# A change to a kernel

A Trainium2 kernel in raw Bass. Each change is traced through the code before it is run; then its result is given, and at the end why.

## The inputs

From the reference program:

~~~python
D_MODEL = 2048
BATCH = 1
SEQ = 256
DEPTH = 1
GRID_W = 64
WIN_R = 8
WIN_C = 16
ATTN_HEADS = 8
HEAD_DIM = 128
D_ATTN = ATTN_HEADS * HEAD_DIM
D_CONV = D_MODEL // 2
CONV_WIDTH = 31
CONV_PAD = CONV_WIDTH // 2
D_FF = -(-8 * D_MODEL // (3 * 256)) * 256
EPS = 1e-6
IN_SPLITS = [D_ATTN, D_ATTN, D_ATTN, D_CONV, D_CONV, D_MODEL, D_MODEL]
N_IN = sum(IN_SPLITS)
MIX_WIDTH = D_MODEL
DSWA_HEADS = (MIX_WIDTH // 2) // HEAD_DIM
DSWA_CONFIGS = ((128, 1), (512, 4), (2048, 16))
ROT_DIM = HEAD_DIM // 4
ROPE_THETA = 500000.0
MLA_HEADS = (MIX_WIDTH // 2) // HEAD_DIM
Q_LORA_RANK = 512
KV_LORA_RANK = 512
QK_NOPE_DIM = 128
QK_ROPE_DIM = 64
V_HEAD_DIM = 128
D_FF_2 = 4 * D_MODEL
Q_BLOCK = 128
NORM_EPS = 1e-6
NEG_INF = -1e30
A_WIDTH = DSWA_HEADS * HEAD_DIM
IN_SPLITS_2 = (A_WIDTH, 2 * A_WIDTH, 3 * A_WIDTH,
             3 * A_WIDTH + Q_LORA_RANK,
             3 * A_WIDTH + Q_LORA_RANK + KV_LORA_RANK)
_drawn_inputs = setup_inputs
def setup_inputs(seed=0):
    out = dict(first_inputs(seed))
    for name, value in second_inputs(seed + 1).items():
        if name != "x":
            out[name + "_2"] = value
    return out
def setup_inputs(seed=0):
    import zlib
    import numpy as np
    out = dict(_drawn_inputs(seed))
    spreads = {}
    factors = {'q_latent_norm_2': 5.379, 'kv_latent_norm_2': 2.881}
    for name, (base, spread) in spreads.items():
        noise = np.random.default_rng([zlib.crc32(name.encode()), seed]).standard_normal(out[name].shape)
        drawn = base * np.exp(spread * noise) if base else spread * noise
        out[name] = __import__('jax').numpy.asarray(drawn.astype(out[name].dtype))
    for name, factor in factors.items():
        out[name] = (out[name] * factor).astype(out[name].dtype)
    return out
~~~

## The kernel

This version passes the check below. Parts that the changes do not touch are left out, as marked.

~~~python
from contextlib import ExitStack
import concourse.bass as bass
from concourse import mybir
F32 = mybir.dt.float32
F32R = mybir.dt.float32r
I32 = mybir.dt.int32
ACT = mybir.ActivationFunctionType
ALU = mybir.AluOpType
AX_X = mybir.AxisListType.X
P = 128
T = 256
D = 2048
H = 8
DH = 128
# ... lines 15 to 19 left out
RANK = 512
ROPE_A = 32
ROPE_B = 64
EPS = 1e-6
N = 512
AHEAD = 4
# ... lines 26 to 33 stand in the diff
for _name, _pairs, _per in STAGES:
    C0[_name] = TOTAL
    TOTAL += _pairs * _per
# ... lines 37 to 44 stand in the diff
_sums = [("x", 8), ("out1", 8), ("h1", 8), ("down1", 8), ("h2", 8), ("latent", 4), ("out2", 8), ("h3", 8),
         ("down2", 8)]
SUMS = {n: sum(k for _, k in _sums[:i + 1]) for i, (n, _) in enumerate(_sums)}
ORDER = [2, 3, 0, 1]
# ... lines 49 to 54 stand in the diff
_c = 0
for _name, _n in GAINS:
    GC[_name] = _c
# ... lines 58 to 61 left out
def build(nc, a, out):
    ctx = ExitStack()
    def sb(name, shape, dt=F32, c=ctx):
        return c.enter_context(nc.sbuf_tensor(name, shape, dt))
    def sem(name):
        return ctx.enter_context(nc.semaphore(name))
# ... lines 68 to 70 left out
    xh = sb("xh", [P, 16, T], F32R)
    xl = sb("xl", [P, 16, T], F32R)
    st = sb("st", [P, 2, 2, N])
    sg = sb("sg", [P, 2, N])
    ident = sb("ident", [P, P])
    ones = sb("ones", [P, P])
    gcol = sb("gcol", [P, NGAIN])
# ... lines 78 to 84 stand in the diff
    qkv = sb("qkv", [P, 2, 3072], c=s1)
    cacc = sb("cacc", [P, 8, T], c=s1)
    oh = sb("oh", [P, 8, T], F32R, c=s1)
# ... lines 88 to 94 stand in the diff
    ost1 = sb("ost1", [P, 2, DH], c=s1)
    wdw = sb("wdw", [P, 8, 32], c=s1)
# ... lines 97 to 114 left out
    gpost = sb("gpost", [P, D])
# ... lines 116 to 119 left out
    s3 = ExitStack()
    aqkv = sb("aqkv", [P, 2, 3072], c=s3)
    uq = sb("uq", [P, 2, 1536], c=s3)
    ukv = sb("ukv", [P, 2, 2048], c=s3)
    lh = sb("lh", [P, 8, T], F32R, c=s3)
    ll = sb("ll", [P, 8, T], F32R, c=s3)
    kr = sb("kr", [P, 2, ROPE_B], c=s3)
# ... lines 127 to 138 stand in the diff
    ang = sb("ang", [P, 5, 2, 48], c=s3)
    posi = sb("posi", [P, 2], I32, c=s3)
# ... lines 141 to 148 left out
    psA = ctx.enter_context(nc.psum_tensor("psA", [P, 2, N], F32))
    psB = ctx.enter_context(nc.psum_tensor("psB", [P, 2, N], F32))
    psT = ctx.enter_context(nc.psum_tensor("psT", [P, 2, N], F32))
    ps6 = ctx.enter_context(nc.psum_tensor("ps6", [P, N], F32))
    ps7 = ctx.enter_context(nc.psum_tensor("ps7", [P, N], F32))
# ... lines 154 to 156 left out
    used = sem("used")
    a_free = sem("a_free")
    b_free = sem("b_free")
    tsrc = sem("tsrc")
# ... lines 161 to 172 left out
    gp_in = sem("gp_in")
# ... lines 174 to 177 left out
    acs = sem("acs")
    var_ok = sem("var_ok")
    sq_ok = sem("sq_ok")
    rs_ok = sem("rs_ok")
# ... lines 182 to 189 left out
    xn_ok = sem("xn_ok")
    sil_ok = sem("sil_ok")
# ... lines 192 to 198 stand in the diff
    sm_ok = sem("sm_ok")
    mx_ok = sem("mx_ok")
    ex_ok = sem("ex_ok")
    p_t = sem("p_t")
    p_e = sem("p_e")
    pv_ok = sem("pv_ok")
    ri_ok = sem("ri_ok")
    o_ok = sem("o_ok")
# ... lines 207 to 217 stand in the diff
    out_in = sem("out_in")
    vec = sem("vec")
# ... lines 220 to 224 left out
    w_gu, w_dn, w_in2 = (wview(a[n][0]) for n in ("w_gate_up", "w_down", "w_in_2"))
    w_uq, w_ukv, w_out2 = (wview(a[n][0]) for n in ("w_uq_2", "w_ukv_2", "w_out_2"))
# ... lines 227 to 231 left out
    def flat(v):
        return v.rearrange("p a b -> p (a b)")
    def backwards(v):
        step, count = v.ap[-1]
# ... lines 236 to 239 left out
    def _(sp):
        sp.dma_start(xin[:], x_v).then_inc(x_in, 16)
        sp.dma_start(ident[:], a["ident"]).then_inc(id_in, 16)
        def load(b, per, i, src):
            if not isinstance(i, int) or b + per * i >= 4:
                sp.wait_ge(lo_ready, i * per + (b - 3))
            sp.dma_start(raw[:, b % 4, :].rearrange("p (k n) -> p k n", k=2), src).then_inc(raw_in[b % 4], 16)
        def pair(name, per, i, wa, ca, wb, cb, step, k0=0, perm=None):
            b = C0[name] - per
            for half, (w, c) in enumerate(((wa, ca), (wb, cb))):
                for k in range(per // 2):
                    load(b + half * per // 2 + k, per, i,
                         w[k0 + (perm[k] if perm else k), :, :, bass.ds(i * step + (c - step), N) if step else slice(c, c + N)])
# ... lines 253 to 267 left out
        with sp.Fori(1, 3) as i:
            pair("down1", 44, i, w_dn, 0, w_dn, N, 1024)
        pair("latent", 16, 1, w_in2, 3072, w_in2, 3584, 0, perm=PERM)
# ... lines 271 to 284 stand in the diff
            with sp.Fori(1, 3) as i:
                pair(dn, 32, i, w_dn2, 0, w_dn2, N, 1024, k0=16 * half)
        for g in range(4):
            sp.wait_ge(tsrc, G0["end"] - 3 + g)
            sp.dma_start(out_v[:, :, N * g:N * g + N], hres[:, :, N * g:N * g + N]).then_inc(out_in, 16)
        sp.wait_ge(out_in, 64)
    @block.gpsimd
    def _(pool):
# ... lines 293 to 312 left out
        def head_bias(h):
            for r in range(4):
                src = bass.AP(rpb_tab.tensor, (15 * h + 7 - r) * 128, [[1, 64], [128, 4], [1, 64]])
                dst = bflip[64 * (r % 2):64 * (r % 2) + 64, r // 2, :].rearrange("p (i c) -> p i c", i=4)
                pool.dma_start(dst, src).then_inc(bias_in, 16)
            pool.wait_ge(bias_in, 64 * (h + 1))
            if h >= 1:
                pool.wait_ge(sm_ok, h)
            nc.gpsimd.tensor_tensor(bias[:].rearrange("p m (i c) -> p (m i) c", c=64),
                                    backwards(bflip[:].rearrange("p m (i c) -> p (m i) c", c=64)),
                                    maskq, ALU.add).then_inc(bias_ok, 1)
# ... lines 324 to 337 stand in the diff
        pool.wait_ge(tsrc, G0["f"] - 4)
        pool.dma_start(gpost[:], a["ffn_post_g"].partition_broadcast(P)).then_inc(gp_in, 16)
        pool.wait_ge(tsrc, G0["latent"] - 4)
        pool.dma_start(gpost[:], a["norm_attn_post_2"].partition_broadcast(P)).then_inc(gp_in, 16)
        pool.dma_start(masks[:, 0, :, :], a["log_count"].rearrange("(m p) k -> p m k", p=P)).then_inc(c2_in, 16)
        pool.dma_start(masks[:, 1, :, :], a["causal"].rearrange("(m p) k -> p m k", p=P)).then_inc(c2_in, 16)
        pool.dma_start(posi[:], a["positions_2"][0].rearrange("(m p) -> p m", p=P), allow_slow_non_contiguous=True).then_inc(c2_in, 16)
        pool.dma_start(invf[:], a["inv_freq"].partition_broadcast(P)).then_inc(c2_in, 16)
        def rope(x1, x2, f0, heads, r, step):
            n = heads * r
            for m in range(2):
# ... lines 349 to 356 left out
                nc.gpsimd.tensor_tensor(t[3], x1[:, m], sin, ALU.mult).then_inc(rot, 1)
                pool.wait_ge(rot, step[0] + 1)
                nc.gpsimd.tensor_tensor(x1[:, m], t[0], t[1], ALU.subtract)
                nc.gpsimd.tensor_tensor(x2[:, m], t[2], t[3], ALU.add).then_inc(rot, 1)
                step[0] += 2
        def heads_view(buf, c0, width, lo_, r):
            return buf[:, :, c0:c0 + H * width].rearrange("p m (h w) -> p m h w", w=width)[:, :, :, lo_:lo_ + r]
        step = [0]
# ... lines 365 to 389 stand in the diff
    def _(act):
        def split(b, per=0, it=0):
            if b >= TOTAL:
                return
            act.wait_ge(raw_in[b % 4], raw_value(b, per, it))
            if b >= 4:
                act.wait_ge(used, b + per * it - 3)
            nc.scalar.activation(hi[:, b % 4, :], raw[:, b % 4, :], ACT.Copy).then_inc(hi_ready, 1)
        sums = [0]
        def square(src, dst, k):
            if sums[0] >= 2:
                act.wait_ge(acs, sums[0] - 1)
            nc.scalar.activation(dst, src, ACT.Square, accum_out=k).then_inc(acs, 1)
            sums[0] += 1
        def group_hi(g, dst, gain=None, when=None):
            act.wait_ge(tdone, g + 1 if when is None else when)
            if gain is None:
                nc.scalar.activation(flat(dst), flat(psT[:]), ACT.Copy).then_inc(thi, 1)
                return
            for j in range(4):
                ins = nc.scalar.activation(dst[:, j, :], psT[:, j // 2, T * (j % 2):T * (j % 2) + T], ACT.Copy,
                                           scale=gcol[:, gain + j:gain + j + 1])
            ins.then_inc(thi, 1)
        roots = [0]
        def root(k):
            act.wait_ge(var_ok, roots[0] + 1)
            nc.scalar.activation(stat[:, k, 1, :], stat[:, k, 0, :], ACT.Sqrt).then_inc(sq_ok, 1)
            roots[0] += 1
        def rstd(k, m):
            return stat[:, k, 3, m:m + 1]
# ... lines 420 to 466 left out
        def qk_out(n, dst, busy):
            act.wait_ge(qk_t, n + 1)
            if busy is not None:
                act.wait_ge(sc_ok, busy)
# ... lines 471 to 488 stand in the diff
                n, s = 2 * j + c // 8, c % 8
                if s == 0:
                    qk_out(n, qkt1, n if n else None).then_inc(qk_e, 1)
# ... lines 492 to 497 left out
                if s == 7:
                    ps, free = (psA, a_free) if c < 8 else (psB, b_free)
# ... lines 500 to 510 left out
                if j == 2 and c == 13:
                    act.wait_ge(xn_ok, 1)
                    for t in range(8):
                        ins = nc.scalar.activation(cacc[:, t, :], cacc[:, t, :], ACT.Silu,
                                                   bias=gcol[:, GC["conv_ln_b"] + t:GC["conv_ln_b"] + t + 1],
                                                   scale=gcol[:, GC["conv_ln_g"] + t:GC["conv_ln_g"] + t + 1])
# ... lines 517 to 522 left out
        def merge_pair(it, first):
            b = C0["merge"]
            for c in range(8):
                if not first and c == 1:
                    group_hi(0, xh[:, bass.ds(it * 4 - 4, 4), :], when=it + G0["merged"])
                split(b + c + AHEAD, 8, it)
# ... lines 529 to 547 stand in the diff
                group_hi(g0 + i, xh[:, 4 * q:4 * q + 4, :], gain + 4 * q)
# ... lines 549 to 581 left out
        for c in range(6, 16):
            split(b + c + AHEAD)
        act.wait_ge(ang_ok, 1)
# ... lines 585 to 642 stand in the diff
            for c in range(start if first else 0, 16):
# ... lines 644 to 677 left out
    def _(v):
# ... lines 679 to 683 left out
        def split(b, per=0, it=0):
            if b >= TOTAL:
                return
            v.wait_ge(hi_ready, b + per * it + 1)
            nc.vector.tensor_tensor(lo[:, b % 4, :], raw[:, b % 4, :], hi[:, b % 4, :].bitcast(F32),
                                    ALU.subtract).then_inc(lo_ready, 1)
        def group_lo(g, dst_l, dst_h, gain=None, when=None):
# ... lines 691 to 702 left out
        def variance(k, width, parts, need):
            v.wait_ge(acs, need)
            link(nc.vector.tensor_reduce(stat[:, k, 1, :], ssq[:, k, :, 0:parts], AX_X, ALU.add))
            nc.vector.tensor_scalar(stat[:, k, 0, :], stat[:, k, 1, :], 1.0 / width, EPS, ALU.mult,
                                    ALU.add).then_inc(var_ok, 1)
# ... lines 708 to 713 left out
        def finish(k):
            v.wait_ge(sq_ok, roots[0] + 1)
            roots[0] += 1
            inverse_root(stat[:, k, 0, :], stat[:, k, 1, :], stat[:, k, 2, :], stat[:, k, 1, :],
                         stat[:, k, 3, :]).then_inc(rs_ok, 1)
            v.wait_ge(rs_ok, roots[0])
        def rstd(k, m):
            return stat[:, k, 3, m:m + 1]
# ... lines 722 to 773 left out
        def softmax(n, prob, scale, bias_, first=False):
            v.wait_ge(sc_ok, n + 1)
            if not first:
                v.wait_ge(p_t, n)
            nc.vector.scalar_tensor_tensor(out=flat(prob[:]), in0=ps7[:], scalar=scale, in1=bias_,
# ... lines 779 to 797 stand in the diff
                n, s = 2 * j + c // 8, c % 8
# ... lines 799 to 828 left out
        def merge_pair(it, first):
            b = C0["merge"]
            for c in range(8):
# ... lines 832 to 840 left out
                if c == 7:
# ... lines 842 to 850 left out
                    nc.vector.tensor_tensor(st[:, 0, :, :], st[:, 0, :, :], sg[:], ALU.add).then_inc(tsrc, 1)
                split(b + c + AHEAD, 8, it)
# ... lines 853 to 876 stand in the diff
            def low(i):
                q = ORDER[i]
                group_lo(g0 + i, xl[:, 4 * q:4 * q + 4, :], xh[:, 4 * q:4 * q + 4, :], gain + 4 * q)
            for i, q in enumerate(ORDER):
                if q >= 2:
                    ps = psA if q == 2 else psB
# ... lines 883 to 954 left out
        for c in range(6, 16):
            for half, ps in ((0, psA), (1, psB)):
                if c == 7 + 8 * half:
# ... lines 958 to 960 left out
                    ins.then_inc(tsrc, 1)
# ... lines 962 to 964 left out
        v.wait_ge(used, C0["krope"] + 1)
        for m in range(2):
            ins = nc.vector.tensor_scalar(kr[:, m, :], ps6[:, ROPE_B * m:ROPE_B * m + ROPE_B], rstd(4, m), None,
# ... lines 968 to 1002 stand in the diff
            for c in range(start if first else 0, 16):
# ... lines 1004 to 1049 left out
    def _(pe):
        def chunk(out_, x_h, x_l, kts, first, last, b, per=0, it=0):
            pe.wait_ge(lo_ready, b + per * it + 1)
            for i, k in enumerate(kts):
                w_h, w_l = hi[:, b % 4, N * i:N * i + N], lo[:, b % 4, N * i:N * i + N]
                for m in range(2):
                    s_h, s_l = x_h[:, k, P * m:P * m + P], x_l[:, k, P * m:P * m + P]
                    nc.tensor.matmul(out_[:, m, :], s_h, w_h, start=(first and i == 0), stop=False)
                    nc.tensor.matmul(out_[:, m, :], s_h, w_l, start=False, stop=False)
                    ins = nc.tensor.matmul(out_[:, m, :], s_l, w_h, start=False, stop=(last and i == 1))
            ins.then_inc(used, 1)
# ... lines 1061 to 1070 left out
        def pair(name, per, it, x_h, x_l, a_wait, b_wait, hook=None, perm=None, k0=0, start=None):
# ... lines 1072 to 1098 left out
        def pair_at(off, *args, **kw):
            C0["_"] = off
            pair("_", *args, **kw)
        pair_at(C0["conv_in"] + 16, 16, 0, xh, xl, (tsrc, 1), (b_free, 1), z_hook(4))
# ... lines 1103 to 1120 stand in the diff
                if rope_:
# ... lines 1122 to 1162 stand in the diff
                    pe.wait_ge(zeroed, 4)
                    for t in range(8):
# ... lines 1165 to 1167 left out
                if j == 2 and c == 5:
                    pe.wait_ge(csq_ok, 1)
                    for t in range(8):
                        ins = nc.tensor.matmul(psT[:, 1, 0:T], ones[:], csq[:, t, :], start=(t == 0),
# ... lines 1172 to 1178 stand in the diff
            for c in range(8):
                if c == 0:
                    pe.wait_ge(a_free, it + A0["merge"])
                if c == 4 and first:
                    pe.wait_ge(b_free, B0["merge"])
                x_h, x_l, ps = (oh, ol, psA) if c < 4 else (ch, cl, psB)
# ... lines 1185 to 1217 left out
        for m in range(2):
            for k in range(16):
                w_h, w_l = hi[:, s, ROPE_B * k:ROPE_B * k + ROPE_B], lo[:, s, ROPE_B * k:ROPE_B * k + ROPE_B]
                dst = ps6[:, ROPE_B * m:ROPE_B * m + ROPE_B]
# ... lines 1222 to 1224 left out
        ins.then_inc(used, 1)
        def lat_hook(c):
# ... lines 1227 to 1235 stand in the diff
            pe.wait_ge(free, f0 + i // 2)
            k0 = 0 if i < 3 else 4
            for c in range(2):
                chunk(ps, lh, ll, (k0 + 2 * c, k0 + 2 * c + 1), c == 0, c == 1, C0["up_lat"] + 2 * i + c)
        pe.wait_ge(rot, 4)
# ... lines 1241 to 1270 stand in the diff
                    if c == 1 and not first:
                        group_t(it * 2 + (G0[u] - 1), st[:, 1, :, :], when=it * 2 + (G0[u] - 4))
# ... lines 1273 to 1275 left out
            waits = (None, None) if half == 0 else ((a_free, A0[up]), (b_free, B0[up]))
            pair(up, 16, 0, xh, xl, *waits, up_hook(0, True), perm=PERM, start=post(G0["h3"]) if half == 0 else None)
# ... lines 1278 to 1320 left out
~~~

## The check

Each version is built for the chip and then run in the instruction-level simulator with its race detector on. The run must end, and the outputs must be finite and agree with the reference within bounds. A version can fail by a data race, a semaphore race, a deadlock, NaN or inf, wrong values, a read of memory that it has not written, or a refusal by the build. The simulator fills memory that was never written with NaN and refuses most reads of bytes that still belong to an earlier tile. The race detector takes semaphore waits and drains, with what follows from them, as order. Queue order serves between TensorE's matmuls and transposes, except in the row-tile case below; on another engine it does not order a compute instruction's write after an earlier compute instruction's read, whatever the distance. It also counts as data races, when nothing orders them, two engines on one PSUM bank and 32-partition quadrant, reads included; two matmuls from different row tiles of one tiling mode into one bank and quadrant; and two Pool instructions in which different Q7 cores both read or both write the same 16 partitions, the cores being counted from each operand's start partition. A wait on an engine's compute instruction covers its earlier compute instructions. Most reads of SBUF or PSUM bytes last written under another tensor's name are refused, padding included.

## Change 1, to the kernel above

~~~diff
--- before.py
+++ after.py
@@ -26,8 +26,8 @@
 SCALE_A = DH ** -0.5
 SCALE_B = (DH + ROPE_B) ** -0.5
 STAGES = [("conv_in", 2, 16), ("qkv", 3, 16), ("gates", 4, 16), ("merge", 4, 8), ("out1", 2, 16),
-          ("ff1", 11, 16), ("down1", 2, 44), ("latent", 1, 16), ("krope", 1, 1), ("aqkv", 3, 16),
-          ("up_lat", 7, 2), ("out2", 2, 16), ("up2a", 4, 16), ("down2a", 2, 32), ("up2b", 4, 16),
+          ("ff1", 11, 16), ("down1", 2, 44), ("latent", 1, 16), ("krope", 1, 1), ("aq", 1, 16),
+          ("up_lat", 7, 2), ("akv", 2, 16), ("out2", 2, 16), ("up2a", 4, 16), ("down2a", 2, 32), ("up2b", 4, 16),
           ("down2b", 2, 32)]
 C0 = {}
 TOTAL = 0
@@ -37,8 +37,8 @@
 A0, B0 = {}, {}
 _a = _b = 0
 for _name, _na, _nb in [("conv_in", 0, 2), ("qkv", 3, 3), ("gates", 4, 4), ("merge", 4, 0), ("out1", 1, 1),
-                        ("ff1", 11, 0), ("down1", 1, 1), ("latent", 0, 0), ("aqkv", 3, 3), ("up_lat", 4, 3),
-                        ("out2", 1, 1), ("up2a", 4, 4), ("down2a", 2, 2), ("up2b", 4, 4), ("down2b", 2, 2)]:
+                        ("ff1", 11, 0), ("down1", 1, 1), ("latent", 0, 0), ("aq", 1, 1), ("up_lat", 4, 3),
+                        ("akv", 2, 2), ("out2", 2, 2), ("up2a", 4, 4), ("down2a", 2, 2), ("up2b", 4, 4), ("down2b", 2, 2)]:
     A0[_name], B0[_name] = _a, _b
     _a += _na
     _b += _nb
@@ -49,6 +49,10 @@
 PERM = [2 * q + i for q in ORDER for i in range(2)]
 G0 = {"x": 0, "z": 4, "merged": 6, "h1": 10, "f": 14, "h2": 25, "latent": 29, "h3": 31, "u0": 35, "u1": 43,
       "end": 51}
+HEADS2 = [(8 + i, 3 * i) for i in range(H)] + [(16 + i, 26 + 2 * i) for i in range(H)]
+OUT2 = [(1, 0, 1), (1, 1, 1), (0, 0, 1), (0, 1, 1), (0, 0, 0), (0, 1, 0), (1, 0, 0), (1, 1, 0)]
+def head_steps(slot, offset):
+    return [n for n, first in HEADS2 if first + offset == slot]
 GAINS = [("mix_pre_g", 16), ("ffn_pre_g", 16), ("norm_attn_pre_2", 16), ("norm_mlp_pre_2", 16),
          ("q_latent_norm_2", 4), ("kv_latent_norm_2", 4), ("conv_ln_g", 8), ("conv_ln_b", 8), ("b_dw", 8)]
 GC = {}
@@ -78,7 +82,7 @@
     ssq = sb("ssq", [P, 10, 2, 4])
     stat = sb("stat", [P, 10, 4, 2])
     nmx = sb("nmx", [P, 2])
-    rsum = sb("rsum", [P, 2])
+    rsum = sb("rsum", [P, 2, 2])
     rinv = sb("rinv", [P, 2])
     s1 = ExitStack()
     gates = sb("gates", [P, 2, 4096], c=s1)
@@ -88,7 +92,6 @@
     ol = sb("ol", [P, 8, T], F32R, c=s1)
     bias = sb("bias", [P, 2, T], c=s1)
     bflip = sb("bflip", [P, 2, T], c=s1)
-    stage1 = sb("stage1", [P, 2, 2, DH], c=s1)
     qkt1 = sb("qkt1", [P, 2, T], c=s1)
     prob1 = sb("prob1", [P, 2, T], c=s1)
     pt1 = sb("pt1", [P, 2, T], c=s1)
@@ -127,12 +130,8 @@
     krt = sb("krt", [ROPE_B, T], c=s3)
     qrt = sb("qrt", [ROPE_B, T], c=s3)
     masks = sb("masks", [P, 2, 2, T], c=s3)
-    stage2 = sb("stage2", [P, 2, 2, DH], c=s3)
-    stager = sb("stager", [P, 2, ROPE_B], c=s3)
     qkt2 = sb("qkt2", [P, 2, T], c=s3)
-    s3a = ExitStack()
-    rtmp = sb("rtmp", [P, 4, 256], c=s3a)
-    s3a.close()
+    rtmp = sb("rtmp", [P, 4, 256], c=s3)
     prob2 = sb("prob2", [P, 2, T], c=s3)
     pt2 = sb("pt2", [P, 2, T], c=s3)
     ost2 = sb("ost2", [P, 2, DH], c=s3)
@@ -192,7 +191,6 @@
     ch_ok = sem("ch_ok")
     cl_ok = sem("cl_ok")
     bias_ok = sem("bias_ok")
-    staged = sem("staged")
     qk_t = sem("qk_t")
     qk_e = sem("qk_e")
     sc_ok = sem("sc_ok")
@@ -207,11 +205,9 @@
     o_t = sem("o_t")
     o_hi = sem("o_hi")
     o_lo = sem("o_lo")
-    kr_ok = sem("kr_ok")
     kr_e = sem("kr_e")
     kr_t = sem("kr_t")
     krt_ok = sem("krt_ok")
-    tab = sem("tab")
     ang_ok = sem("ang_ok")
     sin_ok = sem("sin_ok")
     rot = sem("rot")
@@ -271,14 +267,17 @@
         sp.wait_ge(lo_ready, C0["krope"] - 3)
         sp.dma_start(raw[:, C0["krope"] % 4, :].rearrange("p (k n) -> p k n", k=16), w_kr)\
             .then_inc(raw_in[C0["krope"] % 4], 16)
-        with sp.Fori(1, 4) as i:
-            pair("aqkv", 16, i, w_in2, 0, w_in2, N, 1024, perm=PERM)
+        pair("aq", 16, 1, w_in2, 0, w_in2, N, 0, perm=PERM)
         for i in range(7):
             w, c = (w_uq, N * i) if i < 3 else (w_ukv, N * (i - 3))
             for k in range(2):
                 load(C0["up_lat"] + 2 * i + k, 0, 0, w[k, :, :, c:c + N])
         with sp.Fori(1, 3) as i:
-            pair("out2", 16, i, w_out2, 0, w_out2, N, 1024)
+            pair("akv", 16, i, w_in2, 1024, w_in2, 1024 + N, 1024, perm=PERM)
+        for g, (j, bank, rows) in enumerate(OUT2):
+            c = 1024 * j + N * bank
+            for k in range(4):
+                load(C0["out2"] + 4 * g + k, 0, 0, w_out2[4 * rows + k, :, :, c:c + N])
         for half, (up, dn) in enumerate((("up2a", "down2a"), ("up2b", "down2b"))):
             with sp.Fori(1, 5) as i:
                 pair(up, 16, i, w_up2, 4096 * half, w_up2, 4096 * half + N, 1024, perm=PERM)
@@ -324,14 +323,6 @@
             pool.wait_ge(bias_ok, h + 1)
         for h in range(H):
             head_bias(h)
-            if h == 0:
-                pool.wait_ge(a_free, A0["gates"])
-                pool.wait_ge(b_free, B0["gates"])
-            if h >= 1:
-                pool.wait_ge(qk_t, h)
-            for i in range(2):
-                cp = nc.gpsimd.tensor_copy(stage1[:, i, :, :], qkv[:, :, 1024 * i + DH * h:1024 * i + DH * h + DH])
-            cp.then_inc(staged, 1)
         pool.wait_ge(tsrc, G0["h1"] - 4)
         pool.dma_start(hres[:], x_v).then_inc(hres_in, 16)
         pool.dma_start(gpost[:], a["mix_post_g"].partition_broadcast(P)).then_inc(gp_in, 16)
@@ -365,25 +356,15 @@
         pool.wait_ge(sin_ok, 2)
         pool.wait_ge(kr_e, 1)
         rope(kr[:, :, 0:32].unsqueeze(2), kr[:, :, 32:64].unsqueeze(2), 0, 1, 32, step)
-        pool.wait_ge(a_free, A0["aqkv"] + 2)
-        pool.wait_ge(b_free, B0["aqkv"] + 2)
-        for i in range(2):
-            rope(heads_view(aqkv, 1024 * i, DH, 0, 16), heads_view(aqkv, 1024 * i, DH, 16, 16), 32, H, 16, step)
+        pool.wait_ge(a_free, A0["aq"] + 1)
+        pool.wait_ge(b_free, B0["aq"] + 1)
+        rope(heads_view(aqkv, 0, DH, 0, 16), heads_view(aqkv, 0, DH, 16, 16), 32, H, 16, step)
         pool.wait_ge(a_free, A0["up_lat"] + 2)
         pool.wait_ge(b_free, B0["up_lat"] + 1)
         rope(heads_view(uq, 0, 192, 128, 32), heads_view(uq, 0, 192, 160, 32), 0, H, 32, step)
-        pool.wait_ge(rot, step[0])
-        with pool.Fori(0, 8) as it:
-            pool.wait_ge(qk_t, it + 8)
-            nc.gpsimd.tensor_copy(stage2[:, 0, :, :], aqkv[:, :, bass.ds(it * DH, DH)])
-            nc.gpsimd.tensor_copy(stage2[:, 1, :, :], aqkv[:, :, bass.ds(it * DH + 1024, DH)]).then_inc(staged, 1)
-        pool.wait_ge(a_free, A0["out2"])
-        pool.wait_ge(b_free, B0["out2"])
-        with pool.Fori(0, 8) as it:
-            pool.wait_ge(qk_t, it + 16)
-            nc.gpsimd.tensor_copy(stager[:], uq[:, :, bass.ds(it * 192 + 128, ROPE_B)])
-            nc.gpsimd.tensor_copy(stage2[:, 0, :, :], uq[:, :, bass.ds(it * 192, DH)])
-            nc.gpsimd.tensor_copy(stage2[:, 1, :, :], ukv[:, :, bass.ds(it * 256, DH)]).then_inc(staged, 1)
+        pool.wait_ge(a_free, A0["akv"] + 1)
+        pool.wait_ge(b_free, B0["akv"] + 1)
+        rope(heads_view(aqkv, 1024, DH, 0, 16), heads_view(aqkv, 1024, DH, 16, 16), 32, H, 16, step)
         pool.wait_ge(tsrc, G0["u0"] - 4)
         pool.dma_start(gpost[:], a["norm_mlp_post_2"].partition_broadcast(P)).then_inc(gp_in, 16)
     @block.scalar
@@ -471,18 +452,20 @@
             return nc.scalar.activation(flat(dst[:]), ps6[:], ACT.Copy)
         def exps(n, prob):
             act.wait_ge(mx_ok, n + 1)
+            if n >= 2:
+                act.wait_ge(o_ok, n - 1)
             for m in range(2):
                 ins = nc.scalar.activation(prob[:, m, :], prob[:, m, :], ACT.Exp, bias=nmx[:, m:m + 1],
-                                           accum_out=rsum[:, m:m + 1])
+                                           accum_out=rsum[:, n % 2, m:m + 1])
             ins.then_inc(ex_ok, 1)
-        def p_out(n, pt, busy):
+        def p_out(n, pt, busy, ps=ps6[:]):
             act.wait_ge(p_t, n + 1)
             if busy is not None:
                 act.wait_ge(pv_ok, busy)
-            nc.scalar.activation(flat(pt[:]), ps6[:], ACT.Copy).then_inc(p_e, 1)
-        def o_high(n, dst):
+            nc.scalar.activation(flat(pt[:]), ps, ACT.Copy).then_inc(p_e, 1)
+        def o_high(n, dst, ps=ps6[:, 0:T]):
             act.wait_ge(o_t, n + 1)
-            nc.scalar.activation(dst, ps6[:, 0:T], ACT.Copy).then_inc(o_hi, 1)
+            nc.scalar.activation(dst, ps, ACT.Copy).then_inc(o_hi, 1)
         for j in range(4):
             b = C0["gates"] + 16 * j
             for c in range(16):
@@ -529,19 +512,19 @@
         merge_pair(0, True)
         with act.Fori(1, 4) as it:
             merge_pair(it, False)
-        def normed_pairs(name, per, k, before=None):
-            for j in range(2):
-                b = C0[name] + per * j
-                for c in range(per):
-                    if before is not None and j == 0 and c == 1:
-                        before()
-                    for half, ps in ((0, psA), (1, psB)):
-                        if c == per // 2 - 1 + half * per // 2:
-                            act.wait_ge(used, b + c + 1)
-                            for m in range(2):
-                                square(ps[:, m, :], sg[:, m, :], ssq[:, k, m, 2 * j + half:2 * j + half + 1])
-                    if j < 1 or c < per - 1:
-                        split(b + c + AHEAD)
+        def normed_pairs(name, per, k, before=None, begin=0, ends=None):
+            ends = ends or [per // 2 - 1, per - 1, per + per // 2 - 1, 2 * per - 1]
+            b = C0[name]
+            for c in range(begin, 2 * per):
+                if before is not None and c == 1:
+                    before()
+                if c in ends:
+                    q = ends.index(c)
+                    act.wait_ge(used, b + c + 1)
+                    for m in range(2):
+                        square((psA, psB)[q % 2][:, m, :], sg[:, m, :], ssq[:, k, m, q:q + 1])
+                if c < 2 * per - 1:
+                    split(b + c + AHEAD)
             root(k)
         def post(name, per, k, g0, gain):
             for i, q in enumerate(ORDER):
@@ -585,58 +568,65 @@
         nc.scalar.activation(ang[:, 1, :, :], ang[:, 3, :, :], ACT.Sin).then_inc(sin_ok, 1)
         nc.scalar.activation(ang[:, 0, :, :], ang[:, 4, :, :], ACT.Sin).then_inc(sin_ok, 1)
         split(C0["krope"] + AHEAD)
-        def aqkv_pair(it, first):
-            b = C0["aqkv"]
-            for c in range(16):
-                if first and c == 1:
-                    act.wait_ge(tsrc, G0["h3"] - 4)
-                    for k in range(2):
-                        for m in range(2):
-                            square(st[:, k, m, :], sg[:, m, :], ssq[:, 5 + k, m, 0:1])
-                    group_hi(29, lh[:, 0:4, :], GC["q_latent_norm_2"])
-                if first and c == 3:
-                    group_hi(30, lh[:, 4:8, :], GC["kv_latent_norm_2"])
-                    root(5)
-                    root(6)
-                for half, ps, free in ((0, psA, a_free), (1, psB, b_free)):
-                    if c == 7 + 8 * half:
-                        act.wait_ge(used, b + 16 * it + c + 1)
-                        if first:
-                            act.wait_ge(rs_ok, 5)
-                        for m in range(2):
-                            ins = nc.scalar.activation(aqkv[:, m, bass.ds(it * 1024 + N * half, N)], ps[:, m, :],
-                                                       ACT.Copy, scale=rstd(4, m))
-                        ins.then_inc(free, 1)
-                split(b + c + AHEAD, 16, it)
-        aqkv_pair(0, True)
-        with act.Fori(1, 3) as it:
-            aqkv_pair(it, False)
+        def aqkv_half(b, c, p):
+            for half, ps, free in ((0, psA, a_free), (1, psB, b_free)):
+                if c == 7 + 8 * half:
+                    act.wait_ge(used, b + c + 1)
+                    for m in range(2):
+                        ins = nc.scalar.activation(aqkv[:, m, 1024 * p + N * half:1024 * p + N * half + N],
+                                                   ps[:, m, :], ACT.Copy, scale=rstd(4, m))
+                    ins.then_inc(free, 1)
+        for c in range(16):
+            if c == 1:
+                act.wait_ge(tsrc, G0["h3"] - 4)
+                for k in range(2):
+                    for m in range(2):
+                        square(st[:, k, m, :], sg[:, m, :], ssq[:, 5 + k, m, 0:1])
+                group_hi(29, lh[:, 0:4, :], GC["q_latent_norm_2"])
+            if c == 3:
+                group_hi(30, lh[:, 4:8, :], GC["kv_latent_norm_2"])
+                root(5)
+                root(6)
+            if c == 7:
+                act.wait_ge(rs_ok, 5)
+            aqkv_half(C0["aq"], c, 0)
+            split(C0["aq"] + c + AHEAD)
+        act.wait_ge(rs_ok, 7)
         for i in range(7):
             ps, free = (psA, a_free) if i % 2 == 0 else (psB, b_free)
             dst, c, k = (uq, N * i, 5) if i < 3 else (ukv, N * (i - 3), 6)
             split(C0["up_lat"] + 2 * i + AHEAD)
             act.wait_ge(used, C0["up_lat"] + 2 * i + 2)
-            act.wait_ge(rs_ok, 7)
             for m in range(2):
                 ins = nc.scalar.activation(dst[:, m, c:c + N], ps[:, m, :], ACT.Copy, scale=rstd(k, m))
             ins.then_inc(free, 1)
             split(C0["up_lat"] + 2 * i + 1 + AHEAD)
+        def heads_slot(slot):
+            for n in head_steps(slot, 5):
+                o_high(n, lh[:, n - 8, :] if n < 16 else xh[:, n - 16, :], psT[:, 0, T:2 * T])
+            for n in head_steps(slot, 3):
+                p_out(n, pt2, n, psT[:, 1, :])
+            for n in head_steps(slot, 2):
+                exps(n, prob2)
+            for n in head_steps(slot, 0):
+                ins = qk_out(n, qkt2, n)
+                if n < 16:
+                    ins = nc.scalar.activation(qrt[:], psT[0:ROPE_B, 0, T:2 * T], ACT.Copy)
+                ins.then_inc(qk_e, 1)
         act.wait_ge(kr_t, 1)
         nc.scalar.activation(krt[:], psT[0:ROPE_B, 0, 0:T], ACT.Copy).then_inc(krt_ok, 1)
-        with act.Fori(0, 8) as it:
-            n = it + 8
-            qk_out(n, qkt2, n).then_inc(qk_e, 1)
-            exps(n, prob2)
-            p_out(n, pt2, n)
-            o_high(n, xh[:, bass.ds(it, 1), :].rearrange("p a t -> p (a t)"))
-        with act.Fori(0, 8) as it:
-            n = it + 16
-            qk_out(n, qkt2, n)
-            nc.scalar.activation(qrt[:], psT[0:ROPE_B, 0, 0:T], ACT.Copy).then_inc(qk_e, 1)
-            exps(n, prob2)
-            p_out(n, pt2, n)
-            o_high(n, xh[:, bass.ds(it + 8, 1), :].rearrange("p a t -> p (a t)"))
-        normed_pairs("out2", 16, 7)
+        for c in range(32):
+            heads_slot(c)
+            aqkv_half(C0["akv"] + c // 16 * 16, c % 16, 1 + c // 16)
+            split(C0["akv"] + c + AHEAD)
+        for c in range(16):
+            heads_slot(32 + c)
+            for half, ps, free in ((0, psA, a_free), (1, psB, b_free)):
+                if c == 3 + 4 * half:
+                    act.wait_ge(used, C0["out2"] + c + 1)
+                    nc.scalar.activation(ukv[:, :, N * half:N * half + N], ps[:], ACT.Copy).then_inc(free, 1)
+            split(C0["out2"] + c + AHEAD)
+        normed_pairs("out2", 16, 7, begin=16, ends=[19, 23, 27, 31])
         post("out2", 16, 8, G0["h3"], GC["norm_mlp_pre_2"])
         def up_pair(name, it, first, g0, start):
             b = C0[name]
@@ -779,19 +769,19 @@
                                            op0=ALU.mult, op1=ALU.add).then_inc(sm_ok, 1)
             v.wait_ge(sm_ok, n + 1)
             nc.vector.tensor_reduce(nmx[:], prob[:], AX_X, ALU.max, negate=True).then_inc(mx_ok, 1)
-        def o_out(n, ost, first=False):
+        def o_out(n, ost, first=False, ps=ps7):
             v.wait_ge(pv_ok, n + 1)
             if not first:
                 v.wait_ge(o_t, n)
-            nc.vector.reciprocal(rinv[:], rsum[:]).then_inc(ri_ok, 1)
+            nc.vector.reciprocal(rinv[:], rsum[:, n % 2, :]).then_inc(ri_ok, 1)
             v.wait_ge(ri_ok, n + 1)
             for m in range(2):
-                ins = nc.vector.tensor_scalar(ost[:, m, :], ps7[:, DH * m:DH * m + DH], rinv[:, m:m + 1],
+                ins = nc.vector.tensor_scalar(ost[:, m, :], ps[:, DH * m:DH * m + DH], rinv[:, m:m + 1],
                                               None, ALU.mult)
             ins.then_inc(o_ok, 1)
-        def o_low(n, dst_l, dst_h):
+        def o_low(n, dst_l, dst_h, ps=ps6[:, 0:T]):
             v.wait_ge(o_hi, n + 1)
-            nc.vector.tensor_tensor(dst_l, ps6[:, 0:T], dst_h.bitcast(F32), ALU.subtract).then_inc(o_lo, 1)
+            nc.vector.tensor_tensor(dst_l, ps, dst_h.bitcast(F32), ALU.subtract).then_inc(o_lo, 1)
         cv, cs_, cy, ct_ = (st[:, i // 2, i % 2, 0:T] for i in range(4))
         for j in range(4):
             for c in range(16):
@@ -853,24 +843,25 @@
         merge_pair(0, True)
         with v.Fori(1, 4) as it:
             merge_pair(it, False)
-        def normed_pairs(name, per, k, gains_in, last_group=None):
+        def normed_pairs(name, per, k, gains_in, last_group=None, begin=0, ends=None):
+            ends = ends or [per // 2 - 1, per - 1]
             need = SUMS[name] - 8
-            for j in range(2):
-                b = C0[name] + per * j
-                for c in range(per):
-                    if j == 0 and c == 1 and last_group is not None:
-                        last_group()
-                    for half, ps, free in ((0, psA, a_free), (1, psB, b_free)):
-                        if j == 0 and c == per // 2 - 1 + half * per // 2:
-                            v.wait_ge(acs, need + 2 * half + 2)
-                            if half == 0:
-                                v.wait_ge(gp_in, gains_in)
-                            for m in range(2):
-                                ins = nc.vector.tensor_tensor(st[:, half, m, :], ps[:, m, :],
-                                                              gpost[:, N * half:N * half + N], ALU.mult)
-                            ins.then_inc(free, 1)
-                    if j < 1 or c < per - 1:
-                        split(b + c + AHEAD)
+            b = C0[name]
+            for c in range(begin, 2 * per):
+                if c == 1 and last_group is not None:
+                    last_group()
+                if c in ends:
+                    half = ends.index(c)
+                    v.wait_ge(acs, need + 2 * half + 2)
+                    if half == 0:
+                        v.wait_ge(gp_in, gains_in)
+                    ps, free = ((psA, a_free), (psB, b_free))[half]
+                    for m in range(2):
+                        ins = nc.vector.tensor_tensor(st[:, half, m, :], ps[:, m, :],
+                                                      gpost[:, N * half:N * half + N], ALU.mult)
+                    ins.then_inc(free, 1)
+                if c < 2 * per - 1:
+                    split(b + c + AHEAD)
             variance(k, D, 4, SUMS[name])
             finish(k)
         def post(name, per, k, k_next, g0, gain, sums):
@@ -968,35 +959,31 @@
                                           ALU.mult)
         ins.then_inc(kr_e, 1)
         split(C0["krope"] + AHEAD)
-        def aqkv_pair(it, first):
-            for c in range(16):
-                if first and c == 1:
-                    group_lo(29, ll[:, 0:4, :], lh[:, 0:4, :], GC["q_latent_norm_2"])
-                if first and c == 3:
-                    group_lo(30, ll[:, 4:8, :], lh[:, 4:8, :], GC["kv_latent_norm_2"])
-                    variance(5, RANK, 1, SUMS["latent"])
-                    variance(6, RANK, 1, SUMS["latent"])
-                    finish(5)
-                    finish(6)
-                split(C0["aqkv"] + c + AHEAD, 16, it)
-        aqkv_pair(0, True)
-        with v.Fori(1, 3) as it:
-            aqkv_pair(it, False)
+        for c in range(16):
+            if c == 1:
+                group_lo(29, ll[:, 0:4, :], lh[:, 0:4, :], GC["q_latent_norm_2"])
+            if c == 3:
+                group_lo(30, ll[:, 4:8, :], lh[:, 4:8, :], GC["kv_latent_norm_2"])
+                variance(5, RANK, 1, SUMS["latent"])
+                variance(6, RANK, 1, SUMS["latent"])
+                finish(5)
+                finish(6)
+            split(C0["aq"] + c + AHEAD)
         for c in range(14):
             split(C0["up_lat"] + c + AHEAD)
-        with v.Fori(0, 8) as it:
-            n = it + 8
-            softmax(n, prob2, SCALE_A, flat(masks[:, 0, :, :]))
-            o_out(n, ost2)
-            o_low(n, xl[:, bass.ds(it, 1), :].rearrange("p a t -> p (a t)"),
-                  xh[:, bass.ds(it, 1), :].rearrange("p a t -> p (a t)"))
-        with v.Fori(0, 8) as it:
-            n = it + 16
-            softmax(n, prob2, SCALE_B, flat(masks[:, 1, :, :]))
-            o_out(n, ost2)
-            o_low(n, xl[:, bass.ds(it + 8, 1), :].rearrange("p a t -> p (a t)"),
-                  xh[:, bass.ds(it + 8, 1), :].rearrange("p a t -> p (a t)"))
-        normed_pairs("out2", 16, 7, 48)
+        def heads_slot(slot):
+            for n in head_steps(slot, 5):
+                o_low(n, ll[:, n - 8, :] if n < 16 else xl[:, n - 16, :],
+                      lh[:, n - 8, :] if n < 16 else xh[:, n - 16, :], psT[:, 0, T:2 * T])
+            for n in head_steps(slot, 4):
+                o_out(n, ost2, ps=psT[:, 0, :])
+            for n in head_steps(slot, 1):
+                latent_ = n < 16
+                softmax(n, prob2, SCALE_B if latent_ else SCALE_A, flat(masks[:, int(latent_), :, :]))
+        for c in range(48):
+            heads_slot(c)
+            split(C0["akv"] + c + AHEAD)
+        normed_pairs("out2", 16, 7, 48, begin=16, ends=[19, 23])
         post("out2", 16, 7, 8, G0["h3"], GC["norm_mlp_pre_2"], SUMS["h3"])
         def up_pair(name, it, first, g0, start):
             b = C0[name]
@@ -1103,18 +1090,17 @@
         pair("qkv", 16, 0, xh, xl, (tsrc, 2), (b_free, B0["qkv"]), z_hook(5))
         with pe.Fori(1, 3) as it:
             pair("qkv", 16, it, xh, xl, (a_free, it + A0["qkv"]), (b_free, it + B0["qkv"]))
-        def qk_turn(n, stage, first=False):
-            pe.wait_ge(staged, n + 1)
-            if not first:
-                pe.wait_ge(p_e, n)
-            for i in range(2):
+        def qk_turn(n, q_of, k_of, bank6):
+            if bank6 is not None:
+                pe.wait_ge(*bank6)
+            for i, of in enumerate((q_of, k_of)):
                 for m in range(2):
-                    ins = nc.tensor.transpose(ps6[:, T * i + P * m:T * i + P * m + P], stage[:, i, m, :], ident[:])
+                    ins = nc.tensor.transpose(ps6[:, T * i + P * m:T * i + P * m + P], of(m), ident[:])
             return ins
-        def scores(n, qkt, first=False, rope_=False):
+        def scores(n, qkt, bank7, rope_=False):
             pe.wait_ge(qk_e, n + 1)
-            if not first:
-                pe.wait_ge(o_ok, n)
+            if bank7 is not None:
+                pe.wait_ge(*bank7)
             for m in range(2):
                 ins = nc.tensor.matmul(ps7[:, T * m:T * m + T], qkt[:, 0, P * m:P * m + P], qkt[:, 1, :],
                                        start=True, stop=not rope_)
@@ -1122,41 +1108,47 @@
                     ins = nc.tensor.matmul(ps7[:, T * m:T * m + T], qrt[:, P * m:P * m + P], krt[:],
                                            start=False, stop=True)
             ins.then_inc(sc_ok, 1)
-        def p_turn(n, prob, bank6):
+        def p_turn(n, prob, ps, free):
             pe.wait_ge(ex_ok, n + 1)
-            if bank6 is not None:
-                pe.wait_ge(*bank6)
+            if free is not None:
+                pe.wait_ge(*free)
             for k in range(2):
                 for m in range(2):
-                    ins = nc.tensor.transpose(ps6[:, T * k + P * m:T * k + P * m + P], prob[:, m, P * k:P * k + P],
+                    ins = nc.tensor.transpose(ps[:, T * k + P * m:T * k + P * m + P], prob[:, m, P * k:P * k + P],
                                               ident[:])
             ins.then_inc(p_t, 1)
-        def values(n, pt, v_of):
+        def values(n, pt, ps, v_of, free=None):
             pe.wait_ge(p_e, n + 1)
+            if free is not None:
+                pe.wait_ge(*free)
             for m in range(2):
                 for k in range(2):
-                    ins = nc.tensor.matmul(ps7[:, DH * m:DH * m + DH], pt[:, k, P * m:P * m + P], v_of(k),
+                    ins = nc.tensor.matmul(ps[:, DH * m:DH * m + DH], pt[:, k, P * m:P * m + P], v_of(k),
                                            start=(k == 0), stop=(k == 1))
             ins.then_inc(pv_ok, 1)
-        def o_turn(n, ost, bank6):
+        def o_turn(n, ost, ps, free):
             pe.wait_ge(o_ok, n + 1)
-            pe.wait_ge(*bank6)
+            pe.wait_ge(*free)
             for m in range(2):
-                ins = nc.tensor.transpose(ps6[:, P * m:P * m + P], ost[:, m, :], ident[:])
+                ins = nc.tensor.transpose(ps[:, P * m:P * m + P], ost[:, m, :], ident[:])
             ins.then_inc(o_t, 1)
         for j in range(4):
             def hook(c, j=j):
                 n, s = 2 * j + c // 8, c % 8
                 if s == 0:
-                    qk_turn(n, stage1, first=(n == 0)).then_inc(qk_t, 1)
+                    if n == 0:
+                        pe.wait_ge(b_free, B0["gates"])
+                    qk_turn(n, lambda m: qkv[:, m, DH * n:DH * n + DH],
+                            lambda m: qkv[:, m, 1024 + DH * n:1024 + DH * n + DH],
+                            (p_e, n) if n else None).then_inc(qk_t, 1)
                 if s == 2:
-                    scores(n, qkt1, first=(n == 0))
+                    scores(n, qkt1, (o_ok, n) if n else None)
                 if s == 3 and n:
-                    o_turn(n - 1, ost1, (qk_e, n + 1))
+                    o_turn(n - 1, ost1, ps6, (qk_e, n + 1))
                 if s == 5:
-                    p_turn(n, prob1, (o_lo, n) if n else None)
+                    p_turn(n, prob1, ps6, (o_lo, n) if n else None)
                 if s == 7:
-                    values(n, pt1, lambda k: qkv[:, k, 2048 + DH * n:2048 + DH * n + DH])
+                    values(n, pt1, ps7, lambda k: qkv[:, k, 2048 + DH * n:2048 + DH * n + DH])
                 if j == 2 and c == 0:
                     pe.wait_ge(tap, 8 * TAPS)
                     pe.wait_ge(tlo, G0["merged"])
@@ -1172,7 +1164,7 @@
                                                stop=(t == 7))
                     ins.then_inc(cv_ok, 1)
             pair_at(C0["gates"] + 16 * j, 16, 0, xh, xl, (a_free, A0["gates"] + j), (b_free, B0["gates"] + j), hook)
-        o_turn(7, ost1, (p_e, 8))
+        o_turn(7, ost1, ps6, (p_e, 8))
         pe.wait_ge(o_lo, 8)
         pe.wait_ge(cl_ok, 1)
         def merge_pair(it, first):
@@ -1227,9 +1219,7 @@
             if c in (1, 3):
                 i = c // 2
                 group_t(G0["latent"] + i, st[:, i, :, :], when=G0["latent"] + i - 3)
-        pair("aqkv", 16, 0, xh, xl, (tsrc, 26), (tsrc, 27), lat_hook, perm=PERM)
-        with pe.Fori(1, 3) as it:
-            pair("aqkv", 16, it, xh, xl, (a_free, it + A0["aqkv"]), (b_free, it + B0["aqkv"]), perm=PERM)
+        pair("aq", 16, 0, xh, xl, (tsrc, 26), (tsrc, 27), lat_hook, perm=PERM)
         pe.wait_ge(tlo, G0["latent"] + 2)
         for i in range(7):
             ps, free, f0 = (psA, a_free, A0["up_lat"]) if i % 2 == 0 else (psB, b_free, B0["up_lat"])
@@ -1241,30 +1231,72 @@
         for m in range(2):
             ins = nc.tensor.transpose(psT[0:ROPE_B, 0, P * m:P * m + P], kr[:, m, :], ident[:])
         ins.then_inc(kr_t, 1)
-        pe.wait_ge(krt_ok, 1)
-        pe.wait_ge(kr_e, 1)
-        pe.wait_ge(a_free, A0["aqkv"] + 3)
-        with pe.Fori(0, 8) as it:
-            n = it + 8
-            qk_turn(n, stage2).then_inc(qk_t, 1)
-            scores(n, qkt2)
-            p_turn(n, prob2, None)
-            values(n, pt2, lambda k: aqkv[:, k, bass.ds(it * DH + 2048, DH)])
-            o_turn(n, ost2, (p_e, n + 1))
-            pe.wait_ge(o_lo, n + 1)
-        with pe.Fori(0, 8) as it:
-            n = it + 16
-            qk_turn(n, stage2)
-            for m in range(2):
-                ins = nc.tensor.transpose(psT[0:ROPE_B, 0, P * m:P * m + P], stager[:, m, :], ident[:])
-            ins.then_inc(qk_t, 1)
-            scores(n, qkt2, rope_=True)
-            p_turn(n, prob2, None)
-            values(n, pt2, lambda k: ukv[:, k, bass.ds(it * 256 + DH, DH)])
-            o_turn(n, ost2, (p_e, n + 1))
-            pe.wait_ge(o_lo, n + 1)
+        def heads_slot(slot):
+            for n in head_steps(slot, 5):
+                if n < 15:
+                    pe.wait_ge(qk_e, n + 2)
+                o_turn(n, ost2, psT[:, 0, T:2 * T], (o_lo, n))
+            for n in head_steps(slot, 4):
+                if n == 8:
+                    pe.wait_ge(krt_ok, 1)
+                if n == 20:
+                    pe.wait_ge(b_free, B0["akv"] + 2)
+                if n < 16:
+                    values(n, pt2, psT[:, 0, :], lambda k: ukv[:, k, 256 * (n - 8) + DH:256 * (n - 8) + 2 * DH],
+                           (o_ok, n))
+                else:
+                    if n == 16:
+                        pe.wait_ge(a_free, A0["akv"] + 2)
+                    values(n, pt2, psT[:, 0, :], lambda k: aqkv[:, k, 2048 + DH * (n - 16):2048 + DH * (n - 15)],
+                           (o_ok, n))
+            for n in head_steps(slot, 3):
+                p_turn(n, prob2, psT[:, 1, :], (p_e, n))
+            for n in head_steps(slot, 1):
+                if n == 8:
+                    pe.wait_ge(krt_ok, 1)
+                scores(n, qkt2, (sm_ok, n), rope_=n < 16)
+            for n in head_steps(slot, 0):
+                if n == 8:
+                    pe.wait_ge(b_free, B0["akv"])
+                    pe.wait_ge(kr_e, 1)
+                    pe.wait_ge(rot, 12)
+                if n == 16:
+                    pe.wait_ge(rot, 16)
+                if n < 16:
+                    h = n - 8
+                    ins = qk_turn(n, lambda m: uq[:, m, 192 * h:192 * h + DH],
+                                  lambda m: ukv[:, m, 256 * h:256 * h + DH], (qk_e, n))
+                    pe.wait_ge(o_lo, n - 1)
+                    for m in range(2):
+                        ins = nc.tensor.transpose(psT[0:ROPE_B, 0, T + P * m:T + P * m + P],
+                                                  uq[:, m, 192 * h + DH:192 * h + DH + ROPE_B], ident[:])
+                else:
+                    h = n - 16
+                    ins = qk_turn(n, lambda m: aqkv[:, m, DH * h:DH * h + DH],
+                                  lambda m: aqkv[:, m, 1024 + DH * h:1024 + DH * h + DH], (qk_e, n))
+                ins.then_inc(qk_t, 1)
         for j in range(2):
-            pair_at(C0["out2"] + 16 * j, 16, 0, xh, xl, (a_free, A0["out2"] + j), (b_free, B0["out2"] + j))
+            pair_at(C0["akv"] + 16 * j, 16, 0, xh, xl, (a_free, A0["akv"] + j), (b_free, B0["akv"] + j),
+                    lambda c: heads_slot(16 * j + c), perm=PERM)
+        frees = [(a_free, A0["out2"]), (b_free, B0["out2"]), (a_free, A0["out2"] + 1), (b_free, B0["out2"] + 1),
+                 None, None, (a_free, A0["out2"] + 2), (b_free, B0["out2"] + 2)]
+        for g, (j, bank, rows) in enumerate(OUT2):
+            ps = (psA, psB)[bank]
+            if frees[g] is not None:
+                pe.wait_ge(*frees[g])
+            if g == 0:
+                pe.wait_ge(o_lo, 16)
+            if g >= 6:
+                for m in range(2):
+                    nc.tensor.matmul(ps[:, m, :], ident[:], ukv[:, m, N * bank:N * bank + N], start=True, stop=False)
+            for k in range(4):
+                if g == 4:
+                    pe.wait_ge(o_lo, 16 + 2 * k + 2)
+                x_h, x_l = (lh, ll) if rows else (xh, xl)
+                chunk(ps, x_h, x_l, (2 * k, 2 * k + 1), g < 4 and k == 0, g >= 4 and k == 3,
+                      C0["out2"] + 4 * g + k)
+                if g < 4:
+                    heads_slot(32 + 4 * g + k)
         for half, (up, dn, u) in enumerate((("up2a", "down2a", "u0"), ("up2b", "down2b", "u1"))):
             def up_hook(it, first):
                 def hook(c):
~~~

### Trace

1. The diff, hunk by hunk.
- STAGES: "aqkv" splits into "aq" (16 chunks) and "akv" (32 chunks, after "up_lat"); the total is unchanged.
- A0/B0: aq 1/1, akv 2/2, out2 2/2.
- HEADS2: heads 8..15 (latent) start at slots 0, 3, .., 21; heads 16..23 start at 26, 28, .., 40. OUT2 gives eight groups.
- `rsum` becomes [P,2,2]; `stage1`, `stage2`, `stager` go; `rtmp` moves to `s3`; `staged`, `kr_ok`, `tab` go.
- SP loads follow the new stage order.
- Pool: staging copies removed; rope order kr, q, uq, k.
- ACT: `exps` waits `o_ok`; `p_out` and `o_high` take `ps`; `normed_pairs` flattened; `heads_slot`; copies of psA/psB into `ukv`.
- DVE: `o_out` and `o_low` take `ps`; `heads_slot` over 48 slots.
- PE: transposes read `qkv`, `uq`, `ukv`, `aqkv` directly; values and `o_turn` move to `psT[:, 0]`, the rope transposes within it to columns 256..511, `p_turn` to `psT[:, 1]`; out2 runs in eight groups.

2. Space. In `s3`, 4096 bytes of `rtmp` stay live, while 2048 (`stage2`) and 512 (`stager`) go: 1536 bytes more per partition. Several allocations are left out, so no total can be formed.

3. First block without staging. The Pool waits on `a_free`, `b_free` and `qk_t` vanish. PE now waits `b_free >= B0["gates"]` at n = 0. The second and third qkv pairs wait `a_free >= it + A0["qkv"]`, so the psA halves of q and k (columns 0..511, 1024..1535) are evacuated by then. The psA half of v is covered by `(a_free, A0["gates"] + j)`. The transposes read fp32 SBUF slices of 128 columns against fp32 `ident`, as the `prob` transposes do. `exps(n)` writes `rsum[:, n % 2]` after `o_ok >= n - 1`, which follows the reciprocal of head n-2, the last reader of that half. This part closes.

4. `rot` counts. Each `rope` call adds 2 per m, so 4. The order gives kr 4, q 8, uq 12, k 16. PE waits 4, 12 (head 8 reads rotated `uq`) and 16 (head 16 reads rotated q and k). The counts match.

5. Banks. `psT` is [P, 2, 512] fp32, so `psT[:, 0, :]` is 2048 bytes, one bank. Its users in the new section:
- PE kr transposes into `psT[0:64, 0, 0:256]`; ACT reads them into `krt`.
- PE rope transposes into `psT[0:64, 0, 256:512]`; ACT reads them into `qrt`.
- PE `values` into columns 0:256, all partitions; DVE `o_out` reads them.
- PE `o_turn` into columns 256:512; ACT `o_high` and DVE `o_low` read them.
The Trainium skill, "PSUM — Partial Sum Buffer", states that two engines on one bank and quadrant collide even at disjoint columns, and the check counts such a pair as a data race. Each pair of engines here therefore needs a semaphore.

6. Slot 0, head 8. Is the rope transpose ordered after the `krt` copy? ACT runs `act.wait_ge(kr_t, 1)`, then `activation(krt[:], psT[0:ROPE_B, 0, 0:T], ACT.Copy).then_inc(krt_ok, 1)`. After `kr_t`, PE enters the akv pair and `heads_slot(0)`. Its waits there:
- `a_free >= A0["akv"]`: the up_lat i = 6 evacuation, earlier on ACT than the `krt` copy.
- `b_free >= B0["akv"]`: i = 5, earlier still.
- `kr_e >= 1` (DVE), `rot >= 12` (Pool), `qk_e >= 8`, `o_lo >= 7`: all independent of the copy.
- A chunk waits `lo_ready`; chunks 0..3 of akv were split inside the up_lat loop, before the copy.
Then `transpose(psT[0:ROPE_B, 0, T + P * m:...], uq[...])` writes partitions 0..63 of the bank. The old `pe.wait_ge(krt_ok, 1)` stood before the head loops; now it appears only under offsets 1 and 4, at slots 1 and 4. The body of `pair` is left out; the waits passed to it are those listed. The PE write and the ACT read share the bank and quadrants 0 and 1 with no wait between them: a bank conflict.

7. Slots 3 and 4. ACT in slot 3 runs `p_out(8)` (raises `p_e` to 9), then `qk_out(9)`, then the `qrt` copy from `psT[0:64, 0, 256:512]` (raises `qk_e` to 10). PE in slot 4 runs `values(8)` before `scores(9)`. `values(8)` waits `krt_ok >= 1`, `p_e >= 9` and `o_ok >= 8`; none follows the `qrt` copy of head 9. The `qk_e >= 10` wait sits in `scores(9)`, issued afterwards. The chunk chain lags: ACT's slot 3 precedes `split(b + 7)`, which PE awaits only at chunk 7. So the matmuls into columns 0:256 are unordered against that read. The same holds for `values(n - 1)` against the `qrt` copy of head n up to n = 15.

8. `o_turn` and `o_out`. `o_turn(8)` at slot 5 waits `o_ok >= 9`, `qk_e >= 10` and `o_lo >= 8`, which covers all earlier readers of the bank. The rope transposes of head 10 at slot 6 wait `o_lo >= 9`, after `o_low(8)`. Both are ordered.

9. Heads 16..23. `o_low(16)` reads `psT[:, 0, 256:512]` in DVE slot 31. `values(17)` at slot 32 waits `p_e >= 18` and `o_ok >= 17`. `p_out(17)` follows `o_high(16)` in ACT slot 31, so ACT is covered. `o_ok = 17` comes from `o_out(16)`, which precedes `o_low(16)` on DVE, and no `o_lo >= 17` wait precedes `values(17)`. A third unordered pair, met much later.

10. Progress. Head 16 at slot 26 needs `rot >= 16`, which needs the psB evacuation at c = 15. `values(16)` at slot 30 needs `a_free >= A0["akv"] + 2`, given at c = 23. `values(20)` at slot 38 needs the c = 31 evacuation. `softmax(17)` at slot 29 waits `p_t >= 17` from `p_turn(16)`, slot 29, which needs `exps(16)` of slot 28. The last step, 40 + 5 = 45, lies below 48 on all three engines. No cycle appears.

11. `xh` and `lh` reuse. `o_high(16)` writes `xh[:, 0]` after `o_t >= 17` (slot 31). PERM is [4,5,6,7,0,1,2,3], so tile 0 is last read at chunk 28, before that `o_turn`. `lh` is rewritten only after up_lat's matmuls, through `o_t`.

12. out2. Groups 0 and 1 hold rows 1024.. for columns 1024..2047; ACT parks them in `ukv` at c = 3 and 7 after `used`, later than `values(15)`. Groups 2..5 accumulate columns 0..1023 and end at chunks 19 and 23. DVE frees them, giving `A0["out2"] + 2` and `B0["out2"] + 2`. Groups 6 and 7 reseed through `ident` with `start=True` and end at 27 and 31, matching ACT's `ends`. Group 4 waits `o_lo` 18, 20, 22, 24 for tiles 0..7. The counts agree.

13. Weighing. Counts and progress hold in the printed lines. Three PE writes into the bank `psT[:, 0]` lack an order against another engine's read: slot 0 against the `krt` copy, slot 4 against the `qrt` copy of head 9, slot 32 against `o_low(16)`. The missing order is the same on every schedule. The slot 0 conflict comes first, and step 7 would fail the same way if an unseen wait covered it. The forecast is a data race on a PSUM bank.

Verdict before the run: it fails with a data race (chance of passing: 4 in 100).

### Result

The version failed with a data race.

~~~text
PsumBankConflict: PSUM bank conflict (core 0): PE WRITE(psT) and the earlier Activation READ(psT) both use PSUM bank 4, partitions 0-31, and nothing orders them: the earlier instruction is Activation instruction #773 and engine PE is only synchronized with Activation instructions through #771.
Prior Instruction I-3991 : ACT Activation wait:S[kr_t]>=1 out=[dt.float32@krt_set:[[256, 64], [1, 256]]] in=[dt.float32@psT_set:[[1024, 64], [1, 256]], 0, 1, 0] func=ActivationFunctionType.Copy  update:S[krt_ok]++1
Current Instruction I-13969 :  PE Matmult wait:S[o_lo]>=7 out=[dt.float32@psT_set+256:[[1024, 64], [1, 128]]] in=[dt.float32@ident_set:[[128, 128], [1, 128]], dt.float32@uq_set+128:[[3072, 128], [1, 64]]] start_tensor_calc=True stop_tensor_calc=True is_transpose=True tile_size=(128, 64) tile_position=(0, 0) 
~~~

## Why change 1 failed

Another version passed the same check. Against the failing version (the hunks that bear on the fault; 3 others are left out):

~~~diff
--- before.py
+++ after.py
@@ -1233,27 +1234,23 @@
         ins.then_inc(kr_t, 1)
         def heads_slot(slot):
             for n in head_steps(slot, 5):
+                o_turn(n, ost2, psT[:, 0, T:2 * T], None)
+            for n in head_steps(slot, 4):
                 if n < 15:
                     pe.wait_ge(qk_e, n + 2)
-                o_turn(n, ost2, psT[:, 0, T:2 * T], (o_lo, n))
-            for n in head_steps(slot, 4):
-                if n == 8:
-                    pe.wait_ge(krt_ok, 1)
                 if n == 20:
                     pe.wait_ge(b_free, B0["akv"] + 2)
                 if n < 16:
                     values(n, pt2, psT[:, 0, :], lambda k: ukv[:, k, 256 * (n - 8) + DH:256 * (n - 8) + 2 * DH],
-                           (o_ok, n))
+                           (o_lo, n))
                 else:
                     if n == 16:
                         pe.wait_ge(a_free, A0["akv"] + 2)
                     values(n, pt2, psT[:, 0, :], lambda k: aqkv[:, k, 2048 + DH * (n - 16):2048 + DH * (n - 15)],
-                           (o_ok, n))
+                           (o_lo, n))
             for n in head_steps(slot, 3):
                 p_turn(n, prob2, psT[:, 1, :], (p_e, n))
             for n in head_steps(slot, 1):
-                if n == 8:
-                    pe.wait_ge(krt_ok, 1)
                 scores(n, qkt2, (sm_ok, n), rope_=n < 16)
             for n in head_steps(slot, 0):
                 if n == 8:
@@ -1266,6 +1263,8 @@
                     h = n - 8
                     ins = qk_turn(n, lambda m: uq[:, m, 192 * h:192 * h + DH],
                                   lambda m: ukv[:, m, 256 * h:256 * h + DH], (qk_e, n))
+                    if n == 8:
+                        pe.wait_ge(krt_ok, 1)
                     pe.wait_ge(o_lo, n - 1)
                     for m in range(2):
                         ins = nc.tensor.transpose(psT[0:ROPE_B, 0, T + P * m:T + P * m + P],
~~~

The rule is on the Trainium skill page "PSUM — Partial Sum Buffer": two engines on one bank and quadrant collide even at disjoint columns. The check counts such a pair as a race.

`psT[:, 0, :]` is 512 fp32 columns, one bank (bank 4 in the message). I-3991 is the copy `krt[:], psT[0:ROPE_B, 0, 0:T]`, reading columns 0..255. I-13969 is head 8's first rope transpose into `psT[0:ROPE_B, 0, T + P * m:...]`, columns 256..383. Both cover partitions 0..63.

The copy also stands in the earlier kernel, where `pe.wait_ge(krt_ok, 1)` preceded the head loops. The change moved that wait to offsets 1 and 4, after the slot 0 transpose. TensorE knows ScalarE only through #771, likely the last `up_lat` evacuation (`a_free`); the copy is #773.

The passing version puts `if n == 8: pe.wait_ge(krt_ok, 1)` before the rope transposes, which is a real order. It also moves `pe.wait_ge(qk_e, n + 2)` in front of `values` and makes `values` wait on `(o_lo, n)`. These cover the trace's second and third conflicts, which were not run as failures.

A chip would be harmed whenever the two overlap in time: that page reports `PSUM_COLLISION` (status 1004) and wrong read data.

The trace in hindsight. The count of three in step 13 is too low: step 7 itself extends its pair to later heads, and step 9, looking only from head 16 on, missed `values(15)` at slot 25 against `o_low(14)` of slot 23, since its `o_ok >= 15` comes from `o_out(14)`, which precedes that read on DVE. Step 6 decided it, naming the pair that the message reports, with the bank rule from step 5. It rested on the left-out body of `pair`, and said so; the result settles that no wait there covers the `krt` copy. Steps 7 and 9 named two later conflicts on the same bank, `values(8)` against the `qrt` copy of head 9 and `values(17)` against `o_low(16)`. Neither was reached in the run, and the passing version has neither. Step 11's chunk 28 assumed how the left-out `pair` applies `perm`, step 4 counted `rot` with part of `rope` left out, and step 2 formed no total; the build found room.

To carry over. When a change packs several results into different columns of one PSUM bank or moves a wait later in a pipelined schedule, list every engine's access to that bank and quadrant slot by slot. Check that each TensorE write waits on the last ScalarE or VectorE read before it, including the one-off read ahead of the first trip.
